# A change to a kernel

A Trainium2 kernel in Tile. Each change is traced through the code before it is run; then its result is given, and at the end why.

## The inputs

From the reference program:

~~~python
D_MODEL = 1024
BATCH = 1
SEQ = 1024
DEPTH = 1
DEC_BATCH = 8
DEC_SEQ = 4
PAST_LEN = 8192
PAGE_SIZE = 128
D_MIX = 2 * D_MODEL
POOL_WIDTH = D_MIX // 4
POOL_WINDOWS = (2, 4, 8, 16)
POOL_GROUPS = len(POOL_WINDOWS)
POOL_GDIM = POOL_WIDTH // POOL_GROUPS
POOL_BUF = max(POOL_WINDOWS) - 1
SSD_WIDTH = D_MIX // 2
SSD_HEAD_DIM = 64
SSD_HEADS = SSD_WIDTH // SSD_HEAD_DIM
SSD_GROUPS = 2
SSD_HPG = SSD_HEADS // SSD_GROUPS
SSD_STATE = 128
SSD_CHUNK = 128
SSD_GN = SSD_GROUPS * SSD_STATE
SSD_CONV_DIM = SSD_WIDTH + 2 * SSD_GN
CONV_WIDTH = 4
LRU_WIDTH = D_MIX // 4
LRU_HEADS = 8
LRU_HDIM = LRU_WIDTH // LRU_HEADS
LRU_C = 8.0
N_MEM = 256
MEM_HEADS = 4
MEM_HDIM = D_MODEL // MEM_HEADS
D_FF = -(-8 * D_MODEL // (3 * 256)) * 256
EPS = 1e-6
OFF_POOL = 0
OFF_Z = OFF_POOL + POOL_WIDTH
OFF_XBC = OFF_Z + SSD_WIDTH
OFF_DT = OFF_XBC + SSD_CONV_DIM
OFF_GATE = OFF_DT + SSD_HEADS
OFF_LRU = OFF_GATE + LRU_WIDTH
N_IN = OFF_LRU + LRU_WIDTH
F32 = jnp.float32
~~~

The reference program's inputs, by name, type and shape:

~~~text
x_prompt: float32 [1, 1024, 1024]
x_sample: float32 [8, 4, 1024]
mem_prompt: float32 [1, 256, 1024]
state_pool: float32 [1, 8, 15, 512]
state_ssd_conv: float32 [1, 8, 3, 1536]
state_ssd: float32 [1, 8, 16, 64, 128]
state_lru_conv: float32 [1, 8, 3, 512]
state_lru: float32 [1, 8, 512]
cache_mem_k: float32 [1, 8, 256, 4, 256]
cache_mem_v: float32 [1, 8, 256, 4, 256]
norm_mix: float32 [1, 1024]
w_in: float32 [1, 1024, 4112]
pool_w: float32 [1, 4, 128, 128]
pool_scale: float32 [1, 512]
ssd_conv_w: float32 [1, 4, 1536]
ssd_conv_b: float32 [1, 1536]
ssd_dt_bias: float32 [1, 16]
ssd_a_log: float32 [1, 16]
ssd_d: float32 [1, 16]
ssd_norm: float32 [1, 1024]
lru_conv_w: float32 [1, 4, 512]
lru_conv_b: float32 [1, 512]
lru_wa: float32 [1, 8, 64, 64]
lru_ba: float32 [1, 8, 64]
lru_wx: float32 [1, 8, 64, 64]
lru_bx: float32 [1, 8, 64]
lru_lambda: float32 [1, 512]
w_out: float32 [1, 2048, 1024]
norm_mem: float32 [1, 1024]
w_mem_q: float32 [1, 1024, 1024]
w_mem_k: float32 [1, 1024, 1024]
w_mem_v: float32 [1, 1024, 1024]
w_mem_o: float32 [1, 1024, 1024]
norm_ffn: float32 [1, 1024]
w_ffn_gate: float32 [1, 1024, 2816]
w_ffn_up: float32 [1, 1024, 2816]
w_ffn_down: float32 [1, 2816, 1024]
norm_final: float32 [1024]
~~~

## The kernel

This version passes the check below. Parts that the changes do not touch are left out, as marked.

~~~python
import heapq
import itertools
from contextlib import ExitStack
import concourse.bass as bass
import concourse.tile as tile
from concourse import mybir
from concourse._compat import with_exitstack
F32 = mybir.dt.float32
F32R = mybir.dt.float32r
AF = mybir.ActivationFunctionType
OP = mybir.AluOpType
PSUM = bass.MemoryType.PSUM
P = 128
SEQ, NB, NS = 1024, 8, 4
ST = NB * NS
T = SEQ + ST
CW = 352
NCH = 3
LASTP = SEQ - 2 * CW
DM = 1024
KD = DM // P
FF = 2816
FT = FF // P
FGROUPS = ((0, 6), (6, 6), (12, 6), (18, 4))
LAST = ((0, 400), (400, 800), (800, T))
POOL_WINDOWS = (2, 4, 8, 16)
EPS = 1e-6
NCK = SEQ // P
CY = 15 + CW
def _offsets():
    widths = dict(conv=16 * 5, pscale=4, gmix=8, gmem=8, gffn=8, gfin=8, gssd=8, dskip=8, alog=16, dtb=16,
                  lba=4, lbx=4, lam=4, lh0=32, sconv=288, lconv=96, icnt=64)
    out, at = {}, 0
    for k, w in widths.items():
        out[k] = (at, at + w)
        at += w
    return out, at
COFF, NCONST = _offsets()
MOFF = dict(tri=(0, 128), ident=(128, 256), tris=(256, 352), blk=(352, 448), bsel=(448, 456))
NMASK = 456
SOFF, _at = {}, 0
for _k, _w in dict(ppool=60, psconv=36, plconv=12, plru=4, spool=480, ssconv=288, slconv=96, slru=32).items():
    SOFF[_k] = (_at, _at + _w)
    _at += _w
NSMALL = _at
@with_exitstack
def hybrid_step(ctx, tc, xT, memT, consts_d, masks_d, wbd_d, poolw_d, spool_d, w_kv, w_xbc, w_dt, w_lg, w_pool, w_z, h0_d,
                w_out1, w_out2, w_q, kc_d, vc_d, w_o, w_gu, w_down,
                yT, ktT, vN, smallo, pssd, sssd):
    nc = tc.nc
    ctx.enter_context(tc.manual_schedule(engines={mybir.EngineType.PE, mybir.EngineType.SP}))
    cp = ctx.enter_context(tc.tile_pool(name="cp", bufs=1))
    wp = ctx.enter_context(tc.tile_pool(name="wp", bufs=2))
    sl = ctx.enter_context(tc.tile_pool(name="sl", bufs=28))
    ps = ctx.enter_context(tc.tile_pool(name="ps", bufs=4, space=PSUM))
    dr = ctx.enter_context(tc.tile_pool(name="dr", bufs=1, space=bass.MemoryType.DRAM))
    cnt = [0]
    def nm(s):
        cnt[0] += 1
        return f"{s}{cnt[0]}"
    def slot(dt=F32, name="s"):
        return sl.tile([P, T], dt, tag="slot", name=nm(name))
    now, queue = [0], []
    def spawn(gen):
        step(gen)
    def step(gen):
        n = next(gen, None)
        if n is not None:
            heapq.heappush(queue, (now[0] + n, next(order), gen))
    def tick():
        now[0] += 1
        while queue and queue[0][0] <= now[0]:
            step(heapq.heappop(queue)[2])
    def drain():
        while queue:
            tick()
    order = itertools.count()
    def mmps():
        return ps.tile([P, CW], F32, tag="mm", name=nm("mm"), bufs=4)
    def smps(shape=(P, 512), name="sm"):
        return ps.tile(list(shape), F32, tag="sm", name=nm(name), bufs=4)
    def load_split(src, n):
        hi = wp.tile([P, n], F32R, tag="whi", name=nm("whi"), bufs=2, padded_shape=[P, 1024])
        lo = wp.tile([P, n], F32R, tag="wlo", name=nm("wlo"), bufs=2, padded_shape=[P, 1024])
        split_into(src, n, hi, lo)
        return hi, lo
    def split_into(src, n, hi, lo):
        for a in range(0, n, 512):
            b = min(a + 512, n)
            raw = wp.tile([P, b - a], F32, tag="wraw", name=nm("wraw"), bufs=3, padded_shape=[P, 512])
            nc.sync.dma_start(raw, src[:, a:b])
            nc.scalar.activation(hi[:, a:b], raw, AF.Copy)
            nc.vector.tensor_tensor(lo[:, a:b], raw, hi[:, a:b].bitcast(F32), op=OP.subtract)
    def strips():
        lists = [(w_xbc[m], DM) for m in (8, 10, 0, 1, 2, 3, 9, 11, 4, 5, 6, 7)]
        lists += [(w_pool[g], DM) for g in range(4)]
# ... lines 97 to 112 left out
    def unit(out, w, xs, cols, kk):
        whi, wlo = w
        for k in range(kk):
            a, b = k * P, k * P + P
            xh, xl = xs[k]
            nc.tensor.matmul(out, whi[:, a:b], xh[:, cols], start=k == 0, stop=False)
            nc.tensor.matmul(out, whi[:, a:b], xl[:, cols], start=False, stop=False)
            nc.tensor.matmul(out, wlo[:, a:b], xh[:, cols], start=False, stop=k == kk - 1)
            if k == kk // 2 - 1:
                tick()
        tick()
    def ch(c):
        return slice(c * CW, (c + 1) * CW)
    cst = cp.tile([P, NCONST], F32, name="cst")
    msk = cp.tile([P, NMASK], F32, name="msk")
    ones = cp.tile([P, P], F32, name="ones")
    nc.vector.memset(ones, 1.0)
    def cc(name, i=None, n=1):
        a, b = COFF[name]
        return cst[:, a:b] if i is None else cst[:, a + i:a + i + n]
    def mk(name):
        a, b = MOFF[name]
        return msk[:, a:b]
    ident = mk("ident")
    tri = mk("tri")
    tris = mk("tris")[:ST]
    sp = ctx.enter_context(tc.tile_pool(name="sp", bufs=2))
    def newton(r, v, q):
        nc.scalar.activation(q, v, AF.Sqrt)
        nc.vector.reciprocal(r, q)
        nc.vector.tensor_tensor(q, r, r, op=OP.mult)
        nc.vector.tensor_tensor(q, q, v, op=OP.mult)
        nc.vector.tensor_scalar(q, q, -0.5, 1.5, op0=OP.mult, op1=OP.add)
        nc.vector.tensor_tensor(r, r, q, op=OP.mult)
    ready = [True] * NCH
    def rstd(c, acc, rbc, n0=0, n1=2):
        ready[c] = False
        yield n0
        pv = smps(name="pv")
        w = (P, P, CW - 2 * P)
        for t in range(3):
            nc.tensor.matmul(pv[:w[t], t:t + 1], acc[:, t * P:t * P + w[t]], ones[:, :1], start=True, stop=True)
        v = sp.tile([P, 3], F32, tag="nv", name=nm("nv"))
        r = sp.tile([P, 3], F32, tag="nr", name=nm("nr"))
        q = sp.tile([P, 3], F32, tag="nq", name=nm("nq"))
        nc.gpsimd.memset(v, 1.0)
        nc.vector.tensor_scalar(v[:, :2], pv[:, :2], 1.0 / DM, EPS, op0=OP.mult, op1=OP.add)
        nc.vector.tensor_scalar(v[:w[2], 2:], pv[:w[2], 2:3], 1.0 / DM, EPS, op0=OP.mult, op1=OP.add)
        newton(r, v, q)
        yield n1
        pb = smps(name="pb")
        for t in range(3):
            nc.tensor.transpose(pb[:, t * P:t * P + w[t]], r[:w[t], t:t + 1].to_broadcast([w[t], P]), ident[:w[t], :w[t]])
        nc.scalar.activation(rbc[:, ch(c)], pb[:, :CW], AF.Copy)
        ready[c] = True
    def scaled(c, fn):
        while not ready[c]:
            yield 1
        fn()
    def square_into(acc, src, first, tmp, eng=nc.gpsimd):
        if first:
            nc.scalar.activation(acc, src, AF.Square)
        else:
            nc.scalar.activation(tmp, src, AF.Square)
            eng.tensor_tensor(acc, acc, tmp, op=OP.add)
    def upair(hi, lo, src, gname, m, cols):
        nc.scalar.activation(hi[:, cols], src, AF.Copy, scale=cc(gname, m))
        nc.vector.scalar_tensor_tensor(lo[:, cols], src, cc(gname, m), hi[:, cols].bitcast(F32), op0=OP.mult, op1=OP.subtract)
    ya_dram = dr.tile([P, 8, T], F32, name="ya_dram")
    acs_dram = dr.tile([P, P], F32, name="acs_dram")
    h_dram = dr.tile([P, 8, T], F32, name="h_dram")
    mx_ = ExitStack()
    tp = mx_.enter_context(tc.tile_pool(name="tp", bufs=2))
    sd = mx_.enter_context(tc.tile_pool(name="sd", bufs=1))
    outs = sd.tile([P, NSMALL], F32, name="outs")
    def so(name):
        a, b = SOFF[name]
        return outs[:, a:b]
    kv_order = ExitStack()
    kv_order.enter_context(tc.manual_schedule(engines={mybir.EngineType.Activation, mybir.EngineType.DVE}))
    mhi = [slot(F32R, "mhi")[:, :DM].rearrange("p (k m) -> p k m", k=4) for _ in range(2)]
    mlo = [slot(F32R, "mlo")[:, :DM].rearrange("p (k m) -> p k m", k=4) for _ in range(2)]
# ... lines 195 to 197 left out
    def issue(i, pieces=1):
        for a in range(0, DM, DM // pieces):
            nc.sync.dma_start(raws[i % 6][:, a:a + DM // pieces], w_kv[i][:, a:a + DM // pieces])
    def split(i, pieces=1):
        hi, lo = slot(F32R, "kvh")[:, :DM], slot(F32R, "kvl")[:, :DM]
        for a in range(0, DM, DM // pieces):
            b = slice(a, a + DM // pieces)
            nc.scalar.activation(hi[:, b], raws[i % 6][:, b], AF.Copy)
            nc.vector.tensor_tensor(lo[:, b], raws[i % 6][:, b], hi[:, b].bitcast(F32), op=OP.subtract)
        kvw[i] = hi, lo
    mem3 = memT.rearrange("(k p) m -> p k m", p=P)
    def load_mem(j, a, b):
        nc.sync.dma_start(mr[j][:, a:b], mem3[:, 4 * j + a:4 * j + b, :])
    def split_mem(j, a, b):
        for k in range(a, b, 2):
            nc.scalar.activation(mhi[j][:, k:k + 2], mr[j][:, k:k + 2], AF.Copy)
            nc.vector.tensor_tensor(mlo[j][:, k:k + 2], mr[j][:, k:k + 2], mhi[j][:, k:k + 2].bitcast(F32), op=OP.subtract)
    load_mem(0, 0, 2)
    issue(0, 2)
# ... lines 217 to 229 left out
    def beside(i):
        if 0 <= i - 1 < KD:
            x = slot(name="x")
            nc.sync.dma_start(x, xT[(i - 1) * P:(i - 1 + 1) * P, :])
            xs.append(x)
        if i + 4 < 16:
            issue(i + 4)
        if i + 1 < 16:
            split(i + 1)
        k = i - 1 - 2
        if 0 <= k < KD:
            square_into(acc, xs[k], k == 0, slot(name="sq") if k else None, nc.vector if k > 4 else nc.gpsimd)
        if k == KD - 1 + 1:
            for c in range(NCH):
                spawn(rstd(c, acc[:, ch(c)], rb0, 0, 1))
    for m in range(8):
        beside(m)
        pk = ps.tile([P, 256], F32, tag="mm", name=nm("pk"), bufs=4)
        unit(pk, kvw[m], mpairs, slice(0, 256), KD)
        kt = tp.tile([P, 256], F32, tag="cy", name=nm("kt"), bufs=5, padded_shape=[P, CY])
        nc.scalar.activation(kt, pk, AF.Copy)
        nc.scalar.dma_start(ktT[m * P:(m + 1) * P, :], kt)
    wdt = tp.tile([P, KD * 16], F32, tag="cy", name="wdt", bufs=5, padded_shape=[P, CY])
    wdt3 = wdt.rearrange("p (k n) -> p k n", k=KD)
    dpad = slot(F32R, name="dpad")[:, :DM]
    dpad3 = dpad.rearrange("p (k n) -> p k n", k=KD)
    nc.gpsimd.memset(dpad.bitcast(F32), 0.0)
    pv = [ps.tile([P, 512], F32, tag="mm", name=nm("pvv"), bufs=4) for _ in range(4)]
    for k in range(KD):
        beside(8 + k)
        if k == 3:
            nc.sync.dma_start(cst, consts_d)
            nc.sync.dma_start(msk, masks_d)
            nc.sync.dma_start(wdt, w_dt)
        whi, wlo = kvw[8 + k]
        for i in range(2):
            for j in range(2):
                a, e = slice(i * P, (i + 1) * P), slice(j * 512, (j + 1) * 512)
                hi, lo = mpairs[k]
                nc.tensor.matmul(pv[2 * i + j], hi[:, a], whi[:, e], start=k == 0, stop=False)
                nc.tensor.matmul(pv[2 * i + j], lo[:, a], whi[:, e], start=False, stop=False)
                nc.tensor.matmul(pv[2 * i + j], hi[:, a], wlo[:, e], start=False, stop=k == KD - 1)
        tick()
    nc.scalar.activation(dpad3[:, :, :16], wdt3, AF.Copy)
    nc.vector.tensor_tensor(dpad3[:, :, 32:48], wdt3, dpad3[:, :, :16].bitcast(F32), op=OP.subtract)
    drain()
    kv_order.close()
    for i in range(2):
        for j in range(2):
            vn = sd.tile([P, 512], F32, tag="seg", name=nm("vn"), bufs=4)
            if j:
                nc.scalar.activation(vn, pv[2 * i + j], AF.Copy)
            else:
                nc.vector.tensor_copy(vn, pv[2 * i + j])
            nc.scalar.dma_start(vN[i * P:(i + 1) * P, j * 512:j * 512 + 512], vn)
    u.extend((slot(F32R, "uh"), slot(F32R, "ul")) for _ in range(KD))
    for c in range(NCH):
        for k in range(KD):
            x, (hi, lo) = xs[k][:, ch(c)], u[k]
            nc.vector.scalar_tensor_tensor(x, x, cc("gmix", k), rb0[:, ch(c)], op0=OP.mult, op1=OP.mult)
            nc.scalar.activation(hi[:, ch(c)], x, AF.Copy)
            (nc.gpsimd if k % 2 else nc.vector).tensor_tensor(lo[:, ch(c)], x, hi[:, ch(c)].bitcast(F32), op=OP.subtract)
    def softplus(p, x, n):
        tt = lambda tag: tp.tile([P, n], F32, tag=tag, name=nm("sp"), bufs=1, padded_shape=[P, CY])
        e, t, s = tt("lr"), tt("li"), tt("lh")
        nc.vector.tensor_scalar(e, x, -1.0, None, op0=OP.mult)
        nc.vector.tensor_tensor(e, e, x, op=OP.min)
        nc.scalar.activation(e, e, AF.Exp)
        nc.vector.tensor_scalar(t, e, 2.0, None, op0=OP.add)
# ... lines 299 to 308 left out
    dA = sd.tile([P, 144], F32, name="dA")
    acs = sd.tile([P, 144], F32, name="acs")
    dst = sd.tile([P, 144], F32, name="dst")
    eacs = sd.tile([P, 144], F32, name="eacs")
    cd = sd.tile([P, 256], F32, name="cd")
    dt = sd.tile([P, 144], F32, name="dt")
    m4 = sd.tile([P, 4], F32, name="m4")
    hb = sd.tile([P, 8], F32, name="hb")
    def dt_unit(c):
        p = mmps()
        for k in range(KD):
            for j in range(2):
                nc.tensor.matmul(p, dpad3[:, k, :], u[k][j][:, ch(c)], start=k + j == 0, stop=k + j == KD)
        nc.scalar.activation(dtT[:48, ch(c)], p[:48], AF.Copy)
        if c == NCH - 1:
            spawn(time_steps())
    def time_steps():
        dts = tp.tile([48, 96], F32, tag="cy", name="dts", bufs=5, padded_shape=[P, CY])
        nc.vector.tensor_copy(dts.rearrange("p (r t) -> p r t", r=3), dtT[:48, None, SEQ:].to_broadcast([48, 3, ST]))
        yield 3
        pt = smps(name="pdt")
        for t in range(9):
            n = P if t < 8 else 96
            nc.tensor.transpose(pt[:n, t * 48:(t + 1) * 48], dtT[:48, t * P:(t + 1) * P] if t < 8 else dts, ident[:48, :48])
        dtx = tp.tile([P, 144], F32, tag="cy", name="dtx", bufs=5, padded_shape=[P, CY])
        nc.gpsimd.memset(dtx, 0.0)
        dth = lambda n, a, t0, t1: pt[:n, t0 * 48:t1 * 48].rearrange("p (t h) -> p t h", h=48)[:, :, a:a + 16]
        for n, t0, t1 in ((P, 0, 8), (96, 8, 9)):
            d3 = dtx[:n, t0 * 16:t1 * 16].rearrange("p (t h) -> p t h", h=16)
            nc.vector.tensor_tensor(d3, dth(n, 0, t0, t1), cc("dtb")[:n, None, :].to_broadcast([n, t1 - t0, 16]), op=OP.add)
            nc.vector.tensor_tensor(d3, d3, dth(n, 32, t0, t1), op=OP.add)
        softplus(dt, dtx, 144)
        aneg = sd.tile([P, 16], F32, name="aneg")
        nc.scalar.activation(aneg, cc("alog"), AF.Exp)
        nc.vector.tensor_scalar(aneg, aneg, -1.0, None, op0=OP.mult)
        nc.vector.tensor_tensor(dA.rearrange("p (t h) -> p t h", h=16), dt.rearrange("p (t h) -> p t h", h=16),
                                aneg[:, None, :].to_broadcast([P, 9, 16]), op=OP.mult)
        dAb = tp.tile([ST, NB, 16], F32, tag="cy", name="dAb", bufs=5, padded_shape=[P, 23, 16])
        nc.vector.tensor_tensor(dAb, dA[:ST, None, 128:].to_broadcast([ST, NB, 16]),
                                mk("bsel")[:ST][:, :, None].to_broadcast([ST, NB, 16]), op=OP.mult)
        nc.vector.tensor_scalar(m4, cc("lam"), -1.0, None, op0=OP.mult)
        spl = sd.tile([P, 4], F32, name="spl")
# ... lines 351 to 360 left out
        nc.tensor.matmul(pa[:, 288:416], ones[:ST], dAb.rearrange("p b h -> p (b h)"), start=True, stop=True)
        nc.gpsimd.memset(acs, 0.0)
        nc.vector.tensor_copy(acs[:, :128], pa[:, :128])
        nc.vector.tensor_copy(acs[:96, 128:], pa[:96, 128:144])
        nc.gpsimd.memset(dst, 0.0)
        nc.vector.tensor_tensor(dst[:, :128], pa[:, 144:272], acs[:, :128], op=OP.subtract)
        nc.vector.tensor_tensor(dst[:96, 128:], pa[:96, 272:288], acs[:96, 128:], op=OP.subtract)
        nc.scalar.activation(dst, dst, AF.Exp)
        nc.scalar.activation(eacs, acs, AF.Exp)
        nc.scalar.activation(cd[:, :128], pa[:, 144:272], AF.Exp)
        nc.scalar.activation(cd[:, 128:], pa[:, 288:416], AF.Exp)
        yield 4
        pat = smps((P, P), name="pat")
        nc.tensor.transpose(pat, acs[:, :128], ident)
        at = tp.tile([P, P], F32, tag="cy", name="acsT", bufs=5, padded_shape=[P, CY])
        nc.vector.tensor_copy(at, pat)
# ... lines 377 to 380 left out
    def conv_unit(c, psum, conv_i, sstate, pout, sout, prev, y):
        raw = tp.tile([P, 3 + CW], F32, tag="raw", name=nm("raw"), bufs=3)
        if c == 0:
            nc.gpsimd.memset(raw[:, :3], 0.0)
        else:
            nc.gpsimd.tensor_copy(raw[:, :3], prev[:, CW:CW + 3])
        w = [cc("conv", conv_i * 5 + j) for j in range(5)]
        n = CW if c < 2 else LASTP
        nc.scalar.activation(raw[:, 3:], psum, AF.Copy)
        nc.scalar.activation(y, psum, AF.Identity, scale=w[3], bias=w[4])
        for j in (2, 1, 0):
            nc.vector.scalar_tensor_tensor(y[:, :n], raw[:, j:j + n], w[j], y[:, :n], op0=OP.mult, op1=OP.add)
        if c == 2:
            rs = tp.tile([P, NB, 7], F32, tag="rs", name=nm("rs"), bufs=2)
# ... lines 395 to 399 left out
            nc.gpsimd.tensor_copy(smp(sout), rs[:, :, 4:7])
        return raw
    xbc = [None] * 12
    def xbc_proj(tiles):
        for m in tiles:
# ... lines 405 to 407 left out
            for c in range(NCH):
# ... lines 409 to 412 left out
                y = tp.tile([P, CW], F32, tag="cy", name=nm("cy"), bufs=5, padded_shape=[P, CY])
# ... lines 414 to 419 left out
    def ssd_prompt(g):
        Bt, Ct = xbc[8 + g], xbc[10 + g]
        hs = sd.tile([P, 512], F32, tag=f"h{g}", name=nm("h"), bufs=1)
        tk = lambda c: slice(c * P, (c + 1) * P)
        h0 = lambda c: c * 16 + g * 8
        bc8 = lambda t, c: t[:, h0(c):h0(c) + 8][:, :, None].to_broadcast([P, 8, 64])
        def load(c):
            segs = [sd.tile([P, 4, P], F32, tag="seg", name=nm("seg"), bufs=4) for _ in range(2)]
            for q in range(2):
                nc.sync.dma_start(segs[q], acs_dram[None, h0(c) + 4 * q:h0(c) + 4 * q + 4, :].to_broadcast([P, 4, P]))
            return segs
        def first(c, segs):
            ea = sd.tile([P, 4, P], F32, tag="ea", name=nm("ea"), bufs=1)
            for q in range(2):
                seg, h = segs[q], h0(c) + 4 * q
                for i in range(2 if c else 0):
                    half = slice(i * 64, i * 64 + 64)
                    nc.scalar.activation(ea[half, 2 * q:2 * q + 2], seg[half].rearrange("p (j i) l -> p i j l", i=2)[:, i], AF.Exp)
                nc.vector.tensor_tensor(seg, seg, acs[:, h:h + 4][:, :, None].to_broadcast([P, 4, P]), op=OP.subtract)
                nc.vector.tensor_scalar(seg, seg, 0.0, None, op0=OP.min)
                nc.scalar.activation(seg, seg, AF.Exp)
            pcb = smps(name="pcb")
            nc.tensor.matmul(pcb[:, :P], Bt[:, tk(c)], Ct[:, tk(c)], start=True, stop=True)
            nc.tensor.transpose(pcb[:, P:2 * P], Bt[:, tk(c)], ident)
            cbm = sd.tile([P, P], F32, tag="cbm", name=nm("cbm"), bufs=1)
            nc.vector.tensor_tensor(cbm, pcb[:, :P], tri, op=OP.mult)
            btok = sd.tile([P, P], F32, tag="btok", name=nm("btok"), bufs=1)
            nc.scalar.activation(btok, pcb[:, P:2 * P], AF.Copy)
            px = smps(name="px")
            for j in range(4):
                nc.tensor.transpose(px[:, j * P:(j + 1) * P], xbc[4 * g + j][:, tk(c)], ident)
            xdt = sd.tile([P, 512], F32, tag="xdt", name=nm("xdt"), bufs=2)
            nc.vector.tensor_tensor(r8(xdt), r8(px), bc8(dt, c), op=OP.mult)
            xdd = sd.tile([P, 512], F32, tag="xdd", name=nm("xdd"), bufs=1)
            (nc.vector if g else nc.gpsimd).tensor_tensor(r8(xdd), r8(xdt), bc8(dst, c), op=OP.mult)
            for seg in segs:
                nc.gpsimd.tensor_tensor(seg, seg, cbm[:, None, :].to_broadcast([P, 4, P]), op=OP.mult)
            return segs, ea, xdt, xdd, btok
        def second(c, segs, ea, xdt, xdd, btok):
            yt = sd.tile([P, 4, P], F32, tag="yt", name=nm("yt"), bufs=1)
# ... lines 460 to 468 left out
            if c:
                nc.vector.tensor_tensor(hs, hs, pst, op=OP.add)
            else:
                nc.vector.tensor_copy(hs, pst)
            pdg = smps(name="pdg")
# ... lines 474 to 491 left out
    def ssd_sample(g):
# ... lines 493 to 495 left out
        cs = sd.tile([P, ST], F32, tag="cs", name=nm("cs"), bufs=1)
        nc.scalar.activation(cs, Ct[:, tk], AF.Copy)
        rep3 = lambda t: t[:, None, tk].to_broadcast([P, 3, ST])
        ex = sd.tile([ST, 8, 64], F32, tag="hx", name=nm("ex"), bufs=1, padded_shape=[P, 8, 64])
        nc.vector.tensor_copy(ex, eacs[:ST, hsl][:, :, None].to_broadcast([ST, 8, 64]))
        r3 = [tp.tile([P, 96], F32, tag="r3", name=nm("r3"), bufs=5) for _ in range(5)]
        nc.scalar.activation(r3[4].rearrange("p (r t) -> p r t", r=3), rep3(Bt), AF.Copy)
# ... lines 503 to 509 left out
        ebc = sd.tile([P, 4, ST], F32, tag="ebc", name=nm("ebc"), bufs=1)
# ... lines 511 to 514 left out
        cbm = sd.tile([ST, ST], F32, tag="cbms", name=nm("cbms"), bufs=1)
        nc.vector.tensor_tensor(cbm, pcb[:ST, :ST], tris[:, :ST], op=OP.mult)
        b3 = sd.tile([96, P], F32R, tag="b3", name=nm("b3"), bufs=1)
        nc.scalar.activation(b3, pcb[:96, P:2 * P], AF.Copy)
        nc.vector.tensor_tensor(b3[64:96], pcb[64:96, P:2 * P], b3[64:96].bitcast(F32), op=OP.subtract)
        px = smps(name="pxs")
        for j in range(4):
            nc.tensor.transpose(px[:96, j * P:(j + 1) * P], r3[j], ident)
        bcs = lambda t: t[:96, hsl][:, :, None].to_broadcast([96, 8, 64])
        xdt = sd.tile([96, 512], F32, tag=f"h{g}", name=nm("xdts"), bufs=1, padded_shape=[P, 512])
        nc.vector.tensor_tensor(r8(xdt), r8(px[:96]), bcs(dt), op=OP.mult)
        xdd = sd.tile([96, 512], F32, tag="hx", name=nm("xdds"), bufs=1, padded_shape=[P, 512])
        nc.vector.tensor_tensor(r8(xdd), r8(xdt), bcs(dst), op=OP.mult)
        x3 = sd.tile([96, 512], F32R, tag="x3", name=nm("x3"), bufs=1)
        nc.scalar.activation(x3, xdd, AF.Copy)
        nc.vector.tensor_tensor(x3[32:64], xdd[32:64], x3[32:64].bitcast(F32), op=OP.subtract)
        yield 2
        pq = smps(name="pqs")
        for j in range(8):
            nc.tensor.matmul(pq[:ST, j * ST:(j + 1) * ST], dA[:ST, hsl.start + j:hsl.start + j + 1].to_broadcast([ST, ST]),
                             tris[:, :ST], start=True, stop=True)
        seg = sd.tile([ST, 8, ST], F32, tag="segs", name=nm("segs"), bufs=1)
        nc.vector.tensor_tensor(seg, pq[:ST, :256].rearrange("p (h l) -> p h l", h=8),
                                acs[:ST, hsl][:, :, None].to_broadcast([ST, 8, ST]), op=OP.subtract)
        nc.vector.tensor_scalar(seg, seg, 0.0, None, op0=OP.min)
        nc.scalar.activation(seg, seg, AF.Exp)
        nc.vector.tensor_tensor(seg, seg, cbm[:, None, :].to_broadcast([ST, 8, ST]), op=OP.mult)
        yield 5
        ysm = sd.tile([P, 4, ST], F32, tag="ysm", name=nm("ysm"), bufs=1)
        pdia = smps(name="pdia")
        for j in range(8):
            nc.tensor.matmul(pdia[j % 2 * 64:j % 2 * 64 + 64, j // 2 * ST:(j // 2 + 1) * ST], xdt[:ST, j * 64:(j + 1) * 64],
                             seg[:, j, :], start=True, stop=True)
        nc.vector.tensor_copy(ysm, pdia[:, :128].rearrange("p (j l) -> p j l", j=4))
        yof = sd.tile([P, 4, ST], F32, tag="yof", name=nm("yof"), bufs=1)
        for b in range(NB):
            h0 = sd.tile([P, 512], F32, tag="hx" if b % 2 else f"h{g}", name=nm("h0"), bufs=1)
            nc.sync.dma_start(h0, h0_d[b, :, g * 512:(g + 1) * 512])
            bm = sd.tile([96, P], F32R, tag="bm", name=nm("bm"), bufs=1)
# ... lines 554 to 559 left out
            nc.vector.tensor_copy(yof[:, :, b * NS:(b + 1) * NS], pof[:, :16].rearrange("p (j l) -> p j l", j=4))
            nc.gpsimd.tensor_tensor(r8(h0), r8(h0), cd[:, 128 + b * 16 + g * 8:136 + b * 16 + g * 8][:, :, None].to_broadcast([P, 8, 64]),
                                    op=OP.mult)
            pst = smps(name="psts")
# ... lines 564 to 571 left out
    def ssd():
        yield from ssd_prompt(0)
        spawn(ssd_sample(0))
        yield from ssd_prompt(1)
        yield from ssd_sample(1)
    def lru_unit(t, c, p, raw, wbd, a, s, xgs):
        xc = tp.tile([P, CW], F32, tag="cy", name=nm("xc"), bufs=5, padded_shape=[P, CY])
# ... lines 579 to 585 left out
        lt = lambda n: tp.tile([P, CW], F32, tag="l" + n, name=nm("l" + n), bufs=1, padded_shape=[P, CY])
# ... lines 587 to 594 left out
        xg = tp.tile([P, CW], F32, tag="px", name=nm("xg"), bufs=3, padded_shape=[P, CY])
        nc.vector.scalar_tensor_tensor(xg, ti, 1.0, xc, op0=OP.add, op1=OP.mult)
        xgs.append(xg)
        if c < 2:
            return
        nc.scalar.activation(s, s, AF.Sqrt, scale=-1.0)
        nc.gpsimd.memset(s[:, 0:1], 1.0)
# ... lines 602 to 606 left out
        tv = tp.tile([P, NB], F32, tag="tv", name=nm("tv"), bufs=2)
# ... lines 608 to 613 left out
    def gate_unit(t, c, p, s):
        gt = tp.tile([P, CW], F32, tag="cy", name=nm("gt"), bufs=5, padded_shape=[P, CY])
        nc.scalar.activation(gt, p, AF.Gelu_apprx_tanh)
        yield 4
        nc.vector.tensor_tensor(gt, s[:, ch(c)], gt, op=OP.mult)
        nc.scalar.dma_start(ya_dram[:, 4 + t, ch(c)], gt)
    def lru():
        for t in range(4):
            wbd = sd.tile([P, 2, P], F32, tag="wbd", name=nm("wbd"), bufs=2)
# ... lines 623 to 626 left out
            for c in range(NCH):
                p = mmps()
                unit(p, w, u, ch(c), KD)
                spawn(lru_unit(t, c, p, raw, wbd, a, s, xgs))
            w = next(weights)
            for c in range(NCH):
                p = mmps()
                unit(p, w, u, ch(c), KD)
                spawn(gate_unit(t, c, p, s))
    H = 15
    def pool_unit(g, win, c, p, raws, pw):
        n = CW if c < 2 else LASTP
        raw = tp.tile([P, H + CW], F32, tag="px", name=nm("praw"), bufs=3)
        if c == 0:
            nc.gpsimd.memset(raw[:, :H], 0.0)
        else:
            nc.gpsimd.tensor_copy(raw[:, :H], raws[-1][:, CW:CW + H])
        raws.append(raw)
        nc.scalar.activation(raw[:, H:], p, AF.Copy)
        if c == 2:
            rs = tp.tile([P, NB, H + NS], F32, tag="prs", name=nm("prs"), bufs=1)
# ... lines 648 to 651 left out
        pl = tp.tile([P, CW], F32, tag="cy", name=nm("pl"), bufs=5, padded_shape=[P, CY])
        s, L, d, i, lo = raw, H + n, 1, 0, 0
        while d < win:
            o = tp.tile([P, H + CW], F32, tag=("li", "lh")[i], name=nm("pws"), bufs=1)
            lo += d
            (nc.vector if d == 1 or d == 4 else nc.gpsimd).tensor_tensor(o[:, lo:L], s[:, lo:L], s[:, lo - d:L - d], op=OP.add)
            s, i, d = o, 1 - i, 2 * d
        nc.vector.scalar_tensor_tensor(pl[:, :n], s[:, H:H + n], 1.0 / win, raw[:, H:H + n], op0=OP.mult, op1=OP.subtract)
        if c == 0:
            e = tp.tile([P, 16], F32, tag="pe", name=nm("pe"), bufs=1)
            nc.vector.tensor_tensor(e, s[:, H:H + 16], cc("icnt", g * 16, 16), op=OP.mult)
            nc.vector.tensor_tensor(pl[:, :16], e, raw[:, H:H + 16], op=OP.subtract)
        if c == 2:
            s, d, i, lo = rs, 1, 0, 0
            while d < win:
                o = tp.tile([P, NB, H + NS], F32, tag=f"psb{i}", name=nm("psb"), bufs=1)
                lo += d
                nc.gpsimd.tensor_tensor(o[:, :, lo:], s[:, :, lo:], s[:, :, lo - d:H + NS - d], op=OP.add)
                s, i, d = o, 1 - i, 2 * d
            nc.vector.scalar_tensor_tensor(smp(pl[:, n:]), s[:, :, H:], 1.0 / win, rs[:, :, H:], op0=OP.mult, op1=OP.subtract)
        yield 5
        pp = smps((P, CW), name="pp")
        nc.tensor.matmul(pp, pw, pl, start=True, stop=True)
        ya = tp.tile([P, CW], F32, tag="lr", name=nm("ya"), bufs=1, padded_shape=[P, CY])
        nc.scalar.activation(ya, pp, AF.Copy, scale=cc("pscale", g))
        nc.scalar.dma_start(ya_dram[:, g, ch(c)], ya)
    def pool():
        for g, win in enumerate(POOL_WINDOWS):
            pw = sd.tile([P, P], F32, tag="wbd", name=nm("pw"), bufs=2, padded_shape=[P, 2 * P])
            nc.sync.dma_start(pw, poolw_d[:, g])
            w = next(weights)
            raws = []
            for c in range(NCH):
                p = mmps()
                unit(p, w, u, ch(c), KD)
                spawn(pool_unit(g, win, c, p, raws, pw))
    z_pairs = []
    z_acc = []
    def z_proj(ms):
        for m in ms:
            if m == 0:
                z_acc.extend(sd.tile([P, CW], F32, tag="seg", name=nm("zacc"), bufs=4, padded_shape=[P, 512]) for _ in range(NCH))
# ... lines 694 to 696 left out
            for c in range(NCH):
                p = mmps()
                unit(p, w, u, ch(c), KD)
                zt = tp.tile([P, CW], F32, tag="cy", name=nm("zt"), bufs=5, padded_shape=[P, CY])
# ... lines 701 to 703 left out
                sq = tp.tile([P, CW], F32, tag="cy", name=nm("sq"), bufs=5, padded_shape=[P, CY]) if m else None
                square_into(z_acc[c], y, m == 0, sq)
                if m < 3:
                    upair(*z_pairs[m], y, "gssd", m, ch(c))
    xbc_proj((8, 10, 0, 1, 2, 3))
    spawn(ssd())
    xbc_proj((9, 11, 4, 5, 6, 7))
    pool()
# ... lines 712 to 722 left out
    rp = ctx.enter_context(tc.tile_pool(name="rp", bufs=1))
    rbc = rp.tile([P, T], F32, tag="rbc", name="rbc_ssd")
    bp_ = ExitStack()
    bp = bp_.enter_context(tc.tile_pool(name="bp", bufs=1))
    h = [bp.tile([P, T], F32, tag="h", name=nm("h"), bufs=8) for _ in range(8)]
# ... lines 728 to 731 left out
    def reload():
        for i in range(8):
            t = bp.tile([P, T], F32, tag="yr", name=nm("yr"), bufs=2)
            nc.sync.dma_start(t, ya_dram[:, i, :])
            hi, lo = slot(F32R, "yh"), slot(F32R, "yl")
            nc.scalar.activation(hi, t, AF.Copy)
            nc.vector.tensor_tensor(lo, t, hi.bitcast(F32), op=OP.subtract)
            ypairs.append((hi, lo))
            yield 5
    spawn(reload())
    for m in range(8):
# ... lines 743 to 745 left out
        for c in range(NCH):
            p = mmps()
            unit(p, w, z_pairs, ch(c), 8)
            def evac(m=m, c=c, p=p):
                t = bp.tile([P, CW], F32, tag="ev", name=nm("ev"), bufs=3)
                nc.vector.tensor_tensor(t, p, rbc[:, ch(c)], op=OP.mult)
                nc.gpsimd.tensor_tensor(h[m][:, ch(c)], h[m][:, ch(c)], t, op=OP.add)
            spawn(scaled(c, evac))
    drain()
    u = [(slot(F32R, "uh"), slot(F32R, "ul")) for _ in range(8)]
    def residual(m, c, p, acc, first, gname, tmp, last=True):
        hc = h[m][:, ch(c)]
        nc.vector.tensor_tensor(hc, hc, p, op=OP.add)
        if last:
            square_into(acc, hc, first, tmp)
            if gname:
                upair(*u[m], hc, gname, m, ch(c))
    acc = rp.tile([P, T], F32, tag="acc", name="acc_mem", bufs=1)
    for m in range(8):
        w = next(weights)
        for c in range(NCH):
            p = mmps()
            unit(p, w, ypairs, ch(c), 8)
            tmp = bp.tile([P, CW], F32, tag="ev", name=nm("ev"), bufs=3)
# ... lines 770 to 772 left out
    s2 = ctx.enter_context(tc.tile_pool(name="s2", bufs=1))
    slot2 = lambda dt, name: s2.tile([P, T], dt, tag="slot2", name=nm(name), bufs=5)
    with ExitStack() as at:
        ap = at.enter_context(tc.tile_pool(name="ap", bufs=1))
        o = [None] * 8
        qq = [None] * 8
        rt = ap.tile([P, 9], F32, name="rt")
        nrt = ap.tile([P, 9], F32, name="nrt")
        def token_rstd():
            yield 4
            pv = smps(name="pv")
            for t in range(9):
                n = min(P, T - t * P)
                nc.tensor.matmul(pv[:n, t:t + 1], acc[:, t * P:t * P + n], ones[:, :1], start=True, stop=True)
            v = ap.tile([P, 9], F32, name="tv")
            q = ap.tile([P, 9], F32, name="tq")
            nc.gpsimd.memset(v, 1.0)
            nc.vector.tensor_scalar(v[:, :8], pv[:, :8], 1.0 / DM, EPS, op0=OP.mult, op1=OP.add)
            nc.vector.tensor_scalar(v[:ST, 8:], pv[:ST, 8:9], 1.0 / DM, EPS, op0=OP.mult, op1=OP.add)
            newton(rt, v, q)
            nc.vector.tensor_scalar(rt, rt, 1.0 / 16, None, op0=OP.mult)
            nc.vector.tensor_scalar(nrt, rt, -1.0, None, op0=OP.mult)
        def softmax(src, rows, out, t):
            mx = sp.tile([P, 1], F32, tag="mx", name=nm("mx"), bufs=4)
            sm = sp.tile([P, 1], F32, tag="smx", name=nm("smx"), bufs=4)
            nc.vector.tensor_reduce(mx[:rows], src, axis=mybir.AxisListType.X, op=OP.max)
            nc.vector.tensor_tensor(mx[:rows], mx[:rows], nrt[:rows, t:t + 1], op=OP.mult)
            nc.scalar.activation(out, src, AF.Exp, scale=rt[:rows, t:t + 1], bias=mx[:rows], accum_out=sm[:rows])
            nc.vector.reciprocal(sm[:rows], sm[:rows])
            nc.vector.tensor_scalar(out, out, sm[:rows], None, op0=OP.mult)
        def halves(hi, lo, src, eng=nc.vector):
            nc.scalar.activation(hi, src, AF.Copy)
            eng.tensor_tensor(lo, src, hi.bitcast(F32), op=OP.subtract)
        def q_proj(ms):
            for m in ms:
                qq[m] = (slot(F32R, "qh"), slot(F32R, "ql"))
                w = next(weights)
                for c in range(NCH):
                    p = mmps()
                    unit(p, w, u, ch(c), KD)
                    halves(qq[m][0][:, ch(c)], qq[m][1][:, ch(c)], p)
        def raw_tile(src):
            t = ap.tile([P, 2, 256], F32, tag="kvraw", name=nm("kvraw"), bufs=3)
            nc.sync.dma_start(t, src)
            return t
        def cache_pairs():
            ahead = []
            for hd in range(4):
                for src in (kc_d, vc_d):
                    for b in range(NB):
                        hi = ap.tile([P, 2, 256], F32R, tag="kvhi", name=nm("kvhi"), bufs=3)
                        lo = ap.tile([P, 2, 256], F32R, tag="kvlo", name=nm("kvlo"), bufs=3)
                        halves(hi, lo, raw_tile(src[hd, b]), nc.gpsimd if b % 2 else nc.vector)
                        ahead.append((hi, lo))
                        if len(ahead) > 2:
                            yield ahead.pop(0)
            yield from ahead
        def memory_pair(src):
            t = slot2(F32R, "mem")[:, :DM].rearrange("p (s k m) -> p s k m", s=2, k=2)
            halves(t[:, 0], t[:, 1], raw_tile(src))
            return t
        diag = rp.tile([P, T], F32R, tag="rbc", name="diag")
        nc.gpsimd.memset(diag.bitcast(F32), 0.0)
        twice = ap.tile([2 * ST, ST], F32, name="twice")
# ... lines 837 to 839 left out
        def cached(name, side):
# ... lines 841 to 853 left out
            out = ap.tile([2 * ST, 256], F32, tag="cout", name=nm("cout"), bufs=1)
            nc.scalar.activation(out, pr, AF.Copy)
            return out
        def sample_head(hd):
            def queries(k, hi, lo):
                for part, src in ((hi, qq[2 * hd + k][0]), (lo, qq[2 * hd + k][1])):
                    nc.scalar.activation(part, smp(src[:, SEQ:]).bitcast(F32), AF.Copy)
# ... lines 861 to 864 left out
            pr = ap.tile([P, 256], F32, tag="prob", name=nm("probs"), bufs=4)
# ... lines 866 to 878 left out
        def load_keys():
            a = len(kps) * 256
            kps.append(memory_pair(ktT[a:a + 256, :].rearrange("(k p) m -> p k m", p=P)))
        def head(hd):
# ... lines 883 to 885 left out
            for m in (2 * hd, 2 * hd + 1):
                o[m] = slot2(F32, "o") if m in (4, 5) else slot(name="o")
            spawn(sample_head(hd))
            prs, pts = {}, {}
            for lt in range(13):
                if lt < 8:
# ... lines 892 to 896 left out
                    prs[lt] = ap.tile([P, 256], F32, tag="prob", name=nm("prob"), bufs=4)
                    softmax(pss, P, prs[lt], lt)
                if 2 <= lt < 10:
                    i = lt - 2
                    if i % 2 == 0:
                        pts[i // 2] = ap.tile([P, 2, 2, 256], F32R, tag="pt", name=nm("pt"), bufs=2)
# ... lines 903 to 920 left out
        def opairs(g):
            r = []
            for m in range(4 * g, 4 * g + 4):
                hi, lo = slot(F32R, "oh"), slot(F32R, "ol")
                for c in range(NCH):
                    nc.scalar.activation(hi[:, ch(c)], o[m][:, ch(c)], AF.Copy)
                    nc.vector.tensor_tensor(lo[:, ch(c)], o[m][:, ch(c)], hi[:, ch(c)].bitcast(F32), op=OP.subtract)
                r.append((hi, lo))
            return r
        spawn(token_rstd())
        pairs = cache_pairs()
        load_keys()
        q_proj((0, 1))
        for hd in range(3):
            spawn(head(hd))
            q_proj((2 * hd + 2, 2 * hd + 3))
        op0 = opairs(0)
        h = [slot2(F32, "h") if m < 1 else slot(name="h") for m in range(8)]
        nc.sync.dma_start(h[0], h_dram[:, 0, :])
        pace[0] = 2
        spawn(head(3))
        def w_o_half(g, op):
            for m in range(8):
# ... lines 944 to 946 left out
                for c in range(NCH):
                    p = mmps()
                    unit(p, w, op, ch(c), 4)
                    if g:
                        tmp = ap.tile([P, CW], F32, tag="ev", name=nm("ev"), bufs=2)
                        residual(m, c, p, acc[:, ch(c)], m == 0, "gffn", tmp)
                        if m == 7:
                            spawn(rstd(c, acc[:, ch(c)], rbc, 5, 2))
                    else:
                        residual(m, c, p, None, False, None, None, last=False)
        w_o_half(0, op0)
        drain()
        op1 = opairs(1)
        rbc = rp.tile([P, T], F32, tag="rbc", name="rbc_ffn")
        u = [(slot(F32R, "uh"), slot2(F32R, "ul") if m < 4 else slot(F32R, "ul")) for m in range(8)]
        w_o_half(1, op1)
    with tc.tile_pool(name="fp", bufs=1) as fp:
        def hidden(f0, nf):
            hid = []
            for f in range(f0, f0 + nf):
# ... lines 967 to 969 left out
                hl = slot(F32R, "hl") if f - f0 < 3 else fp.tile([P, T], F32R, tag="hl", name=nm("hl"), bufs=3)
                for c in range(NCH):
# ... lines 972 to 974 left out
                    def evac(c=c, pg=pg, pu=pu, hh=hh, hl=hl):
                        t1 = fp.tile([P, CW], F32, tag="t1", name=nm("t1"), bufs=2)
                        t2 = fp.tile([P, CW], F32, tag="t2", name=nm("t2"), bufs=2)
                        nc.vector.tensor_tensor(t1, pg, rbc[:, ch(c)], op=OP.mult)
                        nc.scalar.activation(t1, t1, AF.Silu)
                        nc.vector.tensor_tensor(t2, pu, rbc[:, ch(c)], op=OP.mult)
                        nc.vector.tensor_tensor(t2, t2, t1, op=OP.mult)
                        nc.scalar.activation(hh[:, ch(c)], t2, AF.Copy)
                        nc.vector.tensor_tensor(hl[:, ch(c)], t2, hh[:, ch(c)].bitcast(F32), op=OP.subtract)
                    spawn(scaled(c, evac))
                hid.append((hh, hl))
            return hid
        for f0, nf in FGROUPS[:-1]:
            hid = hidden(f0, nf)
# ... lines 989 to 996 left out
        def last_strip():
            t = slot(F32R, "wd")
            m = len(ws)
            split_into(w_down[m, :, f0 * P:(f0 + nf) * P], nf * P, t[:, :nf * P], t[:, nf * P:2 * nf * P])
            ws.append((t[:, :nf * P], t[:, nf * P:2 * nf * P]))
# ... lines 1002 to 1005 left out
        def finish(a, b, sq, n0, n1):
            yield n0
            n = b - a
            pv = smps(name="pv")
            v, r, q = (fp.tile([P, 4], F32, tag=t, name=nm(t), bufs=2) for t in ("fv", "fr", "fq"))
            nc.gpsimd.memset(v, 1.0)
            cuts = [(t, t * P, min(n, t * P + P)) for t in range(-(-n // P))]
            for t, i, j in cuts:
                nc.tensor.matmul(pv[:j - i, t:t + 1], acc[:, a + i:a + j], ones[:, :1], start=True, stop=False)
                nc.tensor.matmul(pv[:j - i, t:t + 1], sq[:, i:j], ones[:, :1], start=False, stop=True)
            k = n // P
            nc.vector.tensor_scalar(v[:, :k], pv[:, :k], 1.0 / DM, EPS, op0=OP.mult, op1=OP.add)
            if n % P:
                nc.vector.tensor_scalar(v[:n % P, k:k + 1], pv[:n % P, k:k + 1], 1.0 / DM, EPS, op0=OP.mult, op1=OP.add)
            newton(r, v, q)
            yield n1
            pb = smps(name="pb")
            for t, i, j in cuts:
                nc.tensor.transpose(pb[:, i:j], r[:j - i, t:t + 1].to_broadcast([j - i, P]), ident[:j - i, :j - i])
            nc.scalar.activation(rbc[:, a:b], pb[:, :n], AF.Copy)
            for m in (0, 3, 1, 2, 6, 4, 5, 7):
                hc = h[m][:, a:b]
                (nc.gpsimd if m % 3 == 0 else nc.vector).tensor_tensor(hc, hc, rbc[:, a:b], op=OP.mult)
                (nc.sync if m % 3 else nc.scalar).dma_start(yT[m * P:(m + 1) * P, a:b], hc)
        for a, b in LAST:
            for m in range(8):
                p = ps.tile([P, b - a], F32, tag="mm", name=nm("mm"), bufs=4)
                unit(p, ws[m], hid, slice(a, b), nf)
                hc = h[m][:, a:b]
                nc.vector.tensor_tensor(hc, hc, p, op=OP.add)
                sq = fp.tile([P, b - a], F32, tag="sq", name=nm("sq"), bufs=3, padded_shape=[P, 400])
                if m:
                    nc.scalar.activation(sq, hc, AF.Square)
                    if m < 7:
                        nc.gpsimd.tensor_tensor(acc[:, a:b], acc[:, a:b], sq, op=OP.add)
                else:
                    nc.scalar.activation(acc[:, a:b], hc, AF.Square)
                nc.scalar.activation(hc, hc, AF.Copy, scale=cc("gfin", m))
            spawn(finish(a, b, sq, *((6, 4) if b < T else (0, 0))))
        drain()
_OUTS = dict(yT=(DM, T), ktT=(DM, 256), vN=(256, DM), smallo=(P, NSMALL), pssd=(P, DM), sssd=(NB, P, DM))
def _layout(i):
    import numpy as np
    c = np.ascontiguousarray
    def strips(w, kk=None):
        k, m = w.shape
        return c(w.reshape(k // P, P, m // P, P).transpose(2, 1, 0, 3).reshape(m // P, P, k))
    def feat(v):
        f = v.shape[-1]
        v = v.reshape(-1, f // P, P)
        return c(v.transpose(2, 1, 0)).reshape(P, -1)
    def rows(v):
        return np.broadcast_to(v.reshape(1, -1), (P, v.size))
    w_in = i["w_in"][0]
    off = np.cumsum([0, 512, 1024, 1536, 16, 512, 512])
# ... lines 1061 to 1078 left out
    m[:ST, 256:352] = np.tile((ss <= ls) & (ss // NS == ls // NS), 3)
    m[:ST, 352:448] = np.tile(ss // NS == ls // NS, 3)
# ... lines 1081 to 1107 left out
    a["w_down"] = strips(i["w_ffn_down"][0])
    return a
def _unlayout(o):
    import numpy as np
# ... lines 1112 to 1114 left out
    def back(name, *lead):
        a, b = SOFF[name]
        n = int(np.prod(lead))
        return c(s[:, a:b].reshape(P, -1, n).transpose(2, 1, 0).reshape(1, *lead, -1))
    return (c(y[:, :SEQ].T)[None], c(y[:, SEQ:].T).reshape(NB, NS, DM),
            back("ppool", 1, 15), back("psconv", 1, 3), c(o["pssd"].T).reshape(1, 1, 16, 64, P),
            back("plconv", 1, 3), back("plru", 1),
# ... lines 1122 to 1124 left out
def kernel(**inputs):
    import numpy as np
    import concourse.bacc as bacc
    from concourse.bass_utils import run_bass_kernel_spmd
    arrays = _layout({k: np.asarray(v) for k, v in inputs.items()})
    nc = bacc.Bacc("TRN2", target_bir_lowering=False, num_devices=1)
    args = {k: nc.dram_tensor(k, a.shape, mybir.dt.from_np(a.dtype), kind="ExternalInput").ap() for k, a in arrays.items()}
    args |= {k: nc.dram_tensor(k, s, F32, kind="ExternalOutput").ap() for k, s in _OUTS.items()}
    with tile.TileContext(nc) as tc:
        hybrid_step(tc, **args)
    r = run_bass_kernel_spmd(nc, [arrays], core_ids=[0])
    return _unlayout(r.results[0])
~~~

## The check

Each version is built for the chip and then run in the instruction-level simulator with its race detector on. The run must end, and the outputs must be finite and agree with the reference within bounds. A version can fail by a data race, a semaphore race, a deadlock, NaN or inf, wrong values, a read of memory that it has not written, or a refusal by the build. The simulator fills memory that was never written with NaN and refuses most reads of bytes that still belong to an earlier tile. Tile gives a tile its slot at its first write; tiles of one tag take their slots in the order in which the code first writes them, while other ready work may be reordered; a deadlock over slots is found when the kernel is built. The race detector takes semaphore waits and drains, with what follows from them, as order. Queue order serves between TensorE's matmuls and transposes, except in the row-tile case below; on another engine it does not order a compute instruction's write after an earlier compute instruction's read, whatever the distance. It also counts as data races, when nothing orders them, two engines on one PSUM bank and 32-partition quadrant, reads included; two matmuls from different row tiles of one tiling mode into one bank and quadrant; and two Pool instructions in which different Q7 cores both read or both write the same 16 partitions, the cores being counted from each operand's start partition. A wait on an engine's compute instruction covers its earlier compute instructions. Most reads of SBUF or PSUM bytes last written under another tensor's name are refused, padding included.

## Change 1, to the kernel above

~~~diff
--- before.py
+++ after.py
@@ -48,7 +48,7 @@
                 w_out1, w_out2, w_q, kc_d, vc_d, w_o, w_gu, w_down,
                 yT, ktT, vN, smallo, pssd, sssd):
     nc = tc.nc
-    ctx.enter_context(tc.manual_schedule(engines={mybir.EngineType.PE, mybir.EngineType.SP}))
+    ctx.enter_context(tc.manual_schedule(engines={mybir.EngineType.PE, mybir.EngineType.SP, mybir.EngineType.DVE}))
     cp = ctx.enter_context(tc.tile_pool(name="cp", bufs=1))
     wp = ctx.enter_context(tc.tile_pool(name="wp", bufs=2))
     sl = ctx.enter_context(tc.tile_pool(name="sl", bufs=28))
@@ -76,9 +76,9 @@
             tick()
     order = itertools.count()
     def mmps():
-        return ps.tile([P, CW], F32, tag="mm", name=nm("mm"), bufs=4)
+        return ps.tile([P, CW], F32, tag="mm", name=nm("mm"), bufs=3)
     def smps(shape=(P, 512), name="sm"):
-        return ps.tile(list(shape), F32, tag="sm", name=nm(name), bufs=4)
+        return ps.tile(list(shape), F32, tag="sm", name=nm(name), bufs=5)
     def load_split(src, n):
         hi = wp.tile([P, n], F32R, tag="whi", name=nm("whi"), bufs=2, padded_shape=[P, 1024])
         lo = wp.tile([P, n], F32R, tag="wlo", name=nm("wlo"), bufs=2, padded_shape=[P, 1024])
@@ -244,7 +244,7 @@
                 spawn(rstd(c, acc[:, ch(c)], rb0, 0, 1))
     for m in range(8):
         beside(m)
-        pk = ps.tile([P, 256], F32, tag="mm", name=nm("pk"), bufs=4)
+        pk = ps.tile([P, 256], F32, tag="mm", name=nm("pk"), bufs=3)
         unit(pk, kvw[m], mpairs, slice(0, 256), KD)
         kt = tp.tile([P, 256], F32, tag="cy", name=nm("kt"), bufs=5, padded_shape=[P, CY])
         nc.scalar.activation(kt, pk, AF.Copy)
@@ -254,7 +254,7 @@
     dpad = slot(F32R, name="dpad")[:, :DM]
     dpad3 = dpad.rearrange("p (k n) -> p k n", k=KD)
     nc.gpsimd.memset(dpad.bitcast(F32), 0.0)
-    pv = [ps.tile([P, 512], F32, tag="mm", name=nm("pvv"), bufs=4) for _ in range(4)]
+    pv = [ps.tile([P, 512], F32, tag="mm", name=nm("pvv"), bufs=3) for _ in range(3)] + [smps(name="pvv")]
     for k in range(KD):
         beside(8 + k)
         if k == 3:
@@ -1029,7 +1029,7 @@
                 (nc.sync if m % 3 else nc.scalar).dma_start(yT[m * P:(m + 1) * P, a:b], hc)
         for a, b in LAST:
             for m in range(8):
-                p = ps.tile([P, b - a], F32, tag="mm", name=nm("mm"), bufs=4)
+                p = ps.tile([P, b - a], F32, tag="mm", name=nm("mm"), bufs=3)
                 unit(p, ws[m], hid, slice(a, b), nf)
                 hc = h[m][:, a:b]
                 nc.vector.tensor_tensor(hc, hc, p, op=OP.add)
@@ -1041,7 +1041,7 @@
                 else:
                     nc.scalar.activation(acc[:, a:b], hc, AF.Square)
                 nc.scalar.activation(hc, hc, AF.Copy, scale=cc("gfin", m))
-            spawn(finish(a, b, sq, *((6, 4) if b < T else (0, 0))))
+            spawn(finish(a, b, sq, *((3, 3) if b < T else (0, 0))))
         drain()
 _OUTS = dict(yT=(DM, T), ktT=(DM, 256), vN=(256, DM), smallo=(P, NSMALL), pssd=(P, DM), sssd=(NB, P, DM))
 def _layout(i):
~~~

### Trace

**Step 1. The diff, hunk by hunk.**
- Outer `manual_schedule` gains `EngineType.DVE`. VectorE's order becomes program order for the whole kernel, not only inside `kv_order`.
- `mmps` goes from 4 to 3 bufs of tag "mm", and `smps` from 4 to 5 of tag "sm".
- `pk` (tag "mm") goes to 3 bufs.
- The `pv` list becomes three "mm" tiles plus one `smps(name="pvv")`.
- `p` in the `LAST` loop goes to 3 bufs.
- `finish` is spawned with (3, 3) instead of (6, 4) for the first two ranges.

**Step 2. PSUM total.** 3 + 5 = 8 banks of 2 KiB. [P, 512] fp32 is exactly 2048 bytes. PSUM has 8 banks per partition, so it fits.

**Step 3. `pk` and `pv`.** `pk` for m=0,1,2 takes three banks, and m=3 needs m=0's bank. That bank is freed by `nc.scalar.activation(kt, pk, AF.Copy)`, which stands before unit 3. The three "mm" pvv tiles then need the banks of m=5,6,7, whose copies are all earlier in the code. The fourth pvv holds one "sm" bank until after `kv_order.close()`, so the three `rstd` generators have four "sm" banks, as before. `pv[2 * i + j]` still indexes four tiles. Closed.

**Step 4. `rstd` with "nr" bufs=2.** Do three r tiles in one tick block VectorE? `beside(11)` spawns three with (0, 1). The tick after k=3 emits all three first parts, so r2's `reciprocal` needs r0 to be released by r0's transpose, one tick later. Before that transpose PE runs only the `kvw[12]` matmuls. Their split was issued in `beside(11)`, ahead of the newtons on VectorE. PE therefore reaches r0's transpose and r2 gets its slot. This region had VectorE in manual order before too. Closed by `split(i + 1)` in `beside`.

**Step 5. `finish` at (3, 3).** nf=4, so each unit has two ticks: m=0 ticks 1 and 2, m=1 ticks 3 and 4, m=2 ticks 5 and 6. The first part lands in the middle of unit m=1 and the second at the end of unit m=2. `sq` of m=7 is read at tick 3, earlier than before, so it holds its slot for less time. `acc[:, a:b]` of that range is complete in program order. The p tiles are freed by `nc.vector.tensor_tensor(hc, hc, p, op=OP.add)` directly after each unit, so three banks serve.

**Step 6. FFN with 3 "mm" banks.** Let t0 be the end of unit (m=7, c=0) in `w_o_half(1, ...)`. The rstd parts run at t0+5 and t0+7 for c=0, +7 and +9 for c=1, +9 and +11 for c=2. If pg and pu are one unit each, they end at t0+6 and t0+8, and `ready[0]` is set at t0+7, so `scaled` runs its evac at once. At most two banks wait. The lines that make pg and pu are left out.

**Step 7. VectorE in order against the "slot" ring, memory-query phase.** The pool has `bufs=28`. The printed lines give:
- `ypairs`: `hi, lo = slot(F32R, "yh"), slot(F32R, "yl")` for 8 values of i, which is 16 slots. Every unit in the second loop is `unit(p, w, ypairs, ch(c), 8)`, so all 16 stay in use until PE's unit (m=7, c=2).
- `u = [(slot(F32R, "uh"), slot(F32R, "ul")) for _ in range(8)]`: 16 more, each taking its slot at first write, inside `residual` through `upair(*u[m], hc, gname, m, ch(c))`.

Sum: 16 + 16 = 32, against 28.

First trip, m=0: u[0] is written, 18 slots in use. Middle trip, m=3: 24. m=5: 16 + 12 = 28, full. At m=6, c=0 `upair` writes u[6] hi on ScalarE and then lo on VectorE, and no slot is free. The next release needs the last reader of some ypairs tile, in unit (7, 2); `xs[k]` is read for every k there.

**Step 8. Does anything get past that point?** Before the change VectorE could take other ready work: the sums `nc.vector.tensor_tensor(hc, hc, p, op=OP.add)` of (6,1) through (7,2) do not need u[6]. They freed the "mm" banks, PE finished unit (7,2), and the ypairs slots came free. Now VectorE's order is the code's. After the sum of (6,0) comes `scalar_tensor_tensor(lo[:, cols], ..., hi[:, cols]...)` for u[6], which waits for hi and for a slot. The sum of (6,1) stands behind it. PE fills banks for (6,1), (6,2) and (7,0), and unit (7,1) needs a fourth. None comes free, because the sum of (6,1) cannot issue. So (7,2) never runs, ypairs is never released, and u[6] never gets a slot. That is a cycle. Four banks would not avoid it either, since (7,2) would be the fifth tile.

**Step 9. What is unseen there.** The three lines after `tmp = bp.tile(...)` hold the `residual` call, so whether `gname` is given for every m is not printed. `u` is used complete by `q_proj((0, 1))`, and no printed line between writes it, which favours the write inside this loop.

**Step 10. The same shape one phase earlier.** `reload()` emits one pair every 5 ticks, at ticks 0, 5, ..., 35 of a loop of 8·3·2 = 48. If all 16 `z_pairs` tiles are slots, i=0..5 fills 28 and the pair at tick 30 (during m=5) waits for z_pairs, which is read until tick 48. Its `nc.vector.tensor_tensor(lo, t, hi.bitcast(F32), ...)` would then block the `evac` multiplies on VectorE. The allocation of `z_pairs` is left out, so this is only a second candidate, and an earlier one.

**Step 11. Remaining generators.** `gate_unit` holds gt for 4 ticks, which is two units, so c=0's product is emitted before c=2's gt is written. Five "cy" slots look enough from the printed lines, while `lru_unit` and `conv_unit` are partly left out. `cache_pairs` keeps three pairs, and the fourth is written only on the next request, after the first has been handed out; the lines in `cached` that use a pair are left out.

**Step 12. Weighing.** The PSUM split and the `finish` timing hold up. The riskiest edit is VectorE in program order, because two phases write slot tiles ahead of the release that frees their slots. The count in step 7 rests on printed allocations, 32 against 28, and leads to a circular wait between VectorE, PE and the slot pool, possibly met already at step 10. The forecast is that the build reports a deadlock over slots before any value is computed.

Verdict before the run: it deadlocks (chance of passing: 10 in 100).

### Result

The version deadlocked.

~~~text
DeadlockException: Deadlock detected!
Tile diag_8057 (needed by I-8058, InstMemset from kernel.py::835) is waiting for a slot of tag 'rbc' of pool 'rp' (bufs=1); all of that tag's slots are held by rbc_ssd_6319.
Tile nv1991_11662 (needed by I-11665, InstMemset from kernel.py::158) is waiting for a slot of tag 'nv' of pool 'sp' (bufs=2); all of that tag's slots are held by nv1978_11567, nv1982_11607.
Tile yh1152_6905 (needed by I-6907, InstActivation from kernel.py::737) is waiting for a slot of tag 'slot' of pool 'sl' (bufs=28); all of that tag's slots are held by yh1070_6334, yh1097_6483, yh1108_6568, yh1121_6657, yh1132_6742, yh1145_6831, yl1071_6335, yl1098_6484, yl1109_6569, yl1122_6658, yl1133_6743, yl1146_6832, zh1051_6274, zh1053_6276, zh1055_6278, zh1057_6280, zh1059_6282, zh918_5315, zh942_5469, zh969_5625, zl1052_6275, zl1054_6277, zl1056_6279, zl1058_6281, zl1060_6283, zl919_5316, zl943_5470, zl970_5626.
Tile wraw1171_7019 (needed by I-7020, InstDMACopy from kernel.py::91) is waiting for a slot of tag 'wraw' of pool 'wp' (bufs=3); all of that tag's slots are held by wraw1157_6914, wraw1158_6918, wraw1170_7015.
Tile whi1168_7013 (needed by I-7017, InstActivation from kernel.py::92) is waiting for a slot of tag 'whi' of pool 'wp' (bufs=2); all of that tag's slots are held by whi1139_6805, whi1155_6912.
Tile mm1163_6979 (needed by I-6980, InstMatmult from kernel.py::118) is waiting for a slot of tag 'mm' of pool 'ps' (bufs=3); all of that tag's slots are held by mm1150_6878, mm1159_6923, mm1161_6951.
If the tiles on a line above must be live at the same time, raise bufs= for their tag or give some of them another tag.
  line 1133, in kernel: with tile.TileContext(nc) as tc:
~~~

## Trying a fix

Step 10 found it: yh1152 waits at line 737 behind six y pairs and eight z pairs, all 28 slots, with mm1163 outside three full banks. Step 7's phase has the same fault. VectorE must be free to overtake from `reload()` until the FFN; elsewhere program order stays.

~~~diff
--- before.py
+++ after.py
@@ -49,5 +49,7 @@
                 yT, ktT, vN, smallo, pssd, sssd):
     nc = tc.nc
-    ctx.enter_context(tc.manual_schedule(engines={mybir.EngineType.PE, mybir.EngineType.SP, mybir.EngineType.DVE}))
+    ctx.enter_context(tc.manual_schedule(engines={mybir.EngineType.PE, mybir.EngineType.SP}))
+    ve_order = ExitStack()
+    ve_order.enter_context(tc.manual_schedule(engines={mybir.EngineType.DVE}))
     cp = ctx.enter_context(tc.tile_pool(name="cp", bufs=1))
     wp = ctx.enter_context(tc.tile_pool(name="wp", bufs=2))
@@ -739,4 +741,5 @@
             ypairs.append((hi, lo))
             yield 5
+    ve_order.close()
     spawn(reload())
     for m in range(8):
@@ -961,5 +964,5 @@
         u = [(slot(F32R, "uh"), slot2(F32R, "ul") if m < 4 else slot(F32R, "ul")) for m in range(8)]
         w_o_half(1, op1)
-    with tc.tile_pool(name="fp", bufs=1) as fp:
+    with tc.manual_schedule(engines={mybir.EngineType.DVE}), tc.tile_pool(name="fp", bufs=1) as fp:
         def hidden(f0, nf):
             hid = []
~~~

The subtraction for the seventh y pair no longer holds back the `evac` multiplies, so PE can finish the z units and release their slots; the sums of the next loop pass u[6] likewise. PSUM stays at 3 + 5 banks. The risks are three "mm" banks during attention, where `head` is partly left out, and the `wd` slots under VectorE order in the FFN. A pass is more likely than not. Chance of passing: 66 in 100.

The patched version deadlocked.

~~~text
DeadlockException: Deadlock detected!
Tile nv1991_11667 (needed by I-11670, InstMemset from kernel.py::160) is waiting for a slot of tag 'nv' of pool 'sp' (bufs=2); all of that tag's slots are held by nv1978_11572, nv1982_11612.
Tile whi1969_11542 (needed by I-11546, InstActivation from kernel.py::94) is waiting for a slot of tag 'whi' of pool 'wp' (bufs=2); all of that tag's slots are held by whi1955_11459, whi1965_11532.
Tile fv2703_18130 (needed by I-18133, InstMemset from kernel.py::1014) is waiting for a slot of tag 'fv' of pool 'fp' (bufs=2); all of that tag's slots are held by fv2664_17784, fv2685_17969.
Tile wraw2005_11797 (needed by I-11798, InstDMACopy from kernel.py::93) is waiting for a slot of tag 'wraw' of pool 'wp' (bufs=3); all of that tag's slots are held by wraw1971_11544, wraw1972_11548, wraw2004_11793.
[cut]
~~~

### A second try, on top of the first

The first fault is gone: no line shown names `yh` or a pool of the phases that the patch freed; the message is cut. A second fault now shows. By the name counts the weights come one strip ahead, so likely whi1955 and whi1965 are the gate and up strips of f=0, and whi1969 is the next gate. It needs whi1955, which PE reads until the gate unit of c=2. In VectorE's order its `lo` subtraction stands before `newton` of nv1978 and before the first `evac`, while PE waits at the `rstd` transpose and for a fourth "mm" bank. `hidden` repeats this for each f, so VectorE needs its freedom there too. A third whi/wlo pair would cost 8 KiB per partition of unseen space; the `LAST` loop requests no weights and keeps the order.

~~~diff
--- before.py
+++ after.py
@@ -964,5 +964,5 @@
         u = [(slot(F32R, "uh"), slot2(F32R, "ul") if m < 4 else slot(F32R, "ul")) for m in range(8)]
         w_o_half(1, op1)
-    with tc.manual_schedule(engines={mybir.EngineType.DVE}), tc.tile_pool(name="fp", bufs=1) as fp:
+    with tc.tile_pool(name="fp", bufs=1) as fp:
         def hidden(f0, nf):
             hid = []
@@ -1031,4 +1031,5 @@
                 (nc.gpsimd if m % 3 == 0 else nc.vector).tensor_tensor(hc, hc, rbc[:, a:b], op=OP.mult)
                 (nc.sync if m % 3 else nc.scalar).dma_start(yT[m * P:(m + 1) * P, a:b], hc)
+        ve_order.enter_context(tc.manual_schedule(engines={mybir.EngineType.DVE}))
         for a, b in LAST:
             for m in range(8):
@@ -1047,4 +1048,5 @@
             spawn(finish(a, b, sq, *((3, 3) if b < T else (0, 0))))
         drain()
+        ve_order.close()
 _OUTS = dict(yT=(DM, T), ktT=(DM, 256), vN=(256, DM), smallo=(P, NSMALL), pssd=(P, DM), sssd=(NB, P, DM))
 def _layout(i):
~~~

VectorE can run `newton` and `evac` while the prefetched split waits, so the gate and up units proceed on three "mm" banks. In `LAST` each sum follows its unit directly, and the third `finish` finds its fv, fr and fq slots released by earlier PE work. No memory is added. What remains open is the part of the message that was cut, the left-out down projection, and any race or value fault behind the deadlocks. Chance of passing: 77 in 100.

The patched version passed the check.

The run confirms that freeing VectorE from `reload()` to the `LAST` loop cures both deadlocks for the check; it was not run on a chip. VectorE's order there is given up, in attention without a run against it.

"must be free" and "until the FFN": slower pacing of `reload()` is untested, and the FFN needed freedom too. "or a pool": `wp` and `sp` serve the freed phases. "and for a fourth": PE likely stops at the transpose, with pg and pu of c=0 in two banks. "released by earlier PE work": only fr.

## Why change 1 failed

The rule, from the code and the first message: in a fixed order, an instruction waiting for a slot holds back everything after it on that engine. Before the change VectorE could pass the blocked subtract with the `evac` multiplies, which kept TensorE moving until the z tiles were released.

The second fault follows the same rule with another ring. Likely three weight strips are wanted in the FFN, gate, up and the next gate, while "whi" and "wlo" have `bufs=2`. A prefetched split that finds its ring full must not stand on an ordered VectorE ahead of work that TensorE needs to finish with the strips in use, here `newton` and `evac`.

On a chip. The build stops while the instructions are being ordered, so no program exists and nothing reaches a chip.

The trace in hindsight. The forecast was right. Step 10 has the real cycle, but as "only a second candidate", while steps 7, 8 and 12 rest the verdict on a later loop.

Step 8's "PE fills banks for (6,1), (6,2) and (7,0)" is not what happened: the stop is in the z_pairs loop, with no uh or ul among the 28 holders. Whether that later cycle also closes was not run: the patched version has the same 32 against 28 there, with VectorE free to reorder.

Step 10's "(during m=5)" is off: tick 30 closes unit (4,2), since 15 units make 30 ticks. It leaned on the left-out allocation of `z_pairs`; the message settles it at 16 slots.

Step 6 counts banks and ticks, but not the split of a prefetched strip on VectorE, where the second deadlock likely lay. Step 9's unseen `residual` call stays open.

To carry over. When an engine is put into program order, list every generator and every prefetch that writes a tile ahead of its slot's release. Check whether that engine's bank evacuations, or results that TensorE waits for, stand behind the write, starting with the earliest phase and going on to the last.
